# A change to a kernel

A Trainium2 kernel in raw Bass. Each change is traced through the code before it is run; then its result is given, and at the end why.

## The inputs

From the reference program:

~~~python
D_MODEL = 1024
BATCH = 1
SEQ = 512
DEPTH = 4
DEC_BATCH = 8
DEC_SEQ = 8
PAST_LEN = 1024
PAGE_SIZE = 128
N_MIXERS = 3
N_A_LAYERS = (DEPTH + 2) // 3
N_B_LAYERS = (DEPTH + 1) // 3
N_C_LAYERS = DEPTH // 3
A_HEAD = 64
A_HEADS = D_MODEL // A_HEAD
A_DECAY_LORA = 64
A_ICLR_LORA = 64
A_GATE_LORA = 128
A_GN_EPS = 64e-5
A_N_MIX = 6
B_HEAD = 64
B_HEADS = D_MODEL // B_HEAD
Q_BLOCK = 128
C_WIDTH = 3
D_FF = 2816
FFN_WIDTH = 3
RMS_EPS = 1e-6
POOL_NUM = 5
POOL_DEN = 4
kernel_name = "hybrid_rwkv7_fox_shortconv_convffn_step"
~~~

The reference program's inputs, by name, type and shape:

~~~text
x_prompt: float32 [1, 512, 1024]
x_sample: float32 [8, 8, 1024]
state_wkv: float32 [2, 8, 16, 64, 64]
state_shift: float32 [2, 8, 1024]
cache_k: float32 [1, 80, 128, 16, 64]
cache_v: float32 [1, 80, 128, 16, 64]
cache_logf: float32 [1, 80, 128, 16]
state_conv_mix: float32 [1, 8, 2, 1024]
state_conv_ffn: float32 [4, 8, 2, 2816]
page_table: int32 [8, 8]
norm_mix_g: float32 [4, 1024]
norm_ffn_g: float32 [4, 1024]
a_mu: float32 [2, 6, 1024]
a_w_rkv: float32 [2, 3, 1024, 1024]
a_w0: float32 [2, 1024]
a_w1: float32 [2, 1024, 64]
a_w2: float32 [2, 64, 1024]
a_a0: float32 [2, 1024]
a_a1: float32 [2, 1024, 64]
a_a2: float32 [2, 64, 1024]
a_g1: float32 [2, 1024, 128]
a_g2: float32 [2, 128, 1024]
a_k_k: float32 [2, 1024]
a_k_a: float32 [2, 1024]
a_r_k: float32 [2, 16, 64]
a_lnx_g: float32 [2, 1024]
a_lnx_b: float32 [2, 1024]
a_w_out: float32 [2, 1024, 1024]
b_w_in: float32 [1, 1024, 4112]
b_f_bias: float32 [1, 16]
b_q_norm_g: float32 [1, 64]
b_k_norm_g: float32 [1, 64]
b_w_out: float32 [1, 1024, 1024]
c_w_in: float32 [1, 1024, 3072]
c_conv_w: float32 [1, 3, 1024]
c_w_out: float32 [1, 1024, 1024]
f_w_up: float32 [4, 1024, 5632]
f_conv_w: float32 [4, 3, 2816]
f_conv_b: float32 [4, 2816]
f_w_down: float32 [4, 2816, 1024]
~~~

## The kernel

This version passes the check below. Parts that the changes do not touch are left out, as marked.

~~~python
from contextlib import ExitStack
import numpy as np
import concourse.bass as bass
from concourse import mybir
F32 = mybir.dt.float32
F32R = mybir.dt.float32r
I32 = mybir.dt.int32
ALU = mybir.AluOpType
ACT = mybir.ActivationFunctionType
AX = mybir.AxisListType
P = 128
D = 1024
KD = D // P
TP = 512
NS, TS = 8, 8
TSN = NS * TS
T = TP + TSN
# ... lines 18 to 22 left out
CH = 8
# ... lines 24 to 53 left out
def const_columns():
    where, at = {}, 0
    for name, w in (("ones", P), ("ident", P), ("heads", P), ("neg", P), ("identr", P), ("negr", P), ("m8", TSN),
                    ("seq", NS), ("negn", NS * TS), ("qm", TS), ("hs", 30), ("h16", 16), ("s64", TSN), ("hq4", 4),
# ... lines 58 to 61 left out
CONS, NCON = const_columns()
# ... lines 63 to 68 left out
DECAY = float(np.exp(-0.5))
# ... lines 70 to 78 left out
def build_program(nc, I, O, mixers=MIXERS):
# ... lines 80 to 82 left out
    with ctx:
# ... lines 84 to 86 left out
        def sb(name, shape, dt=F32):
            return at(name, shape, dt, m.take(4 * int(np.prod(shape))))
# ... lines 89 to 92 left out
        xh, xl = sb("xh", [KD, T], F32R), sb("xl", [KD, T], F32R)
# ... lines 94 to 96 left out
        ones, ident, heads = (con[:, CONS[k][0]:CONS[k][0] + P] for k in ("ones", "ident", "heads"))
# ... lines 98 to 120 left out
        lf = at("lf", [T], F32, b.take(4 * T))
        nlf = at("nlf", [TP], F32, b.take(4 * TP))
        fq = at("fq", [4, 16], F32, b.take(4 * 64))
        col = at("col", [64], F32, b.take(256))
        pgs = at("pgs", [64], I32, b.take(256))
        KR = 6
        kp = at("kp", [KR, D], F32, b.take(4 * KR * D))
# ... lines 128 to 132 left out
        at_pm = b.take(4 * (8 * P + TSN))
        pm, lfp = at("pm", [8 * P + TSN], F32, at_pm), at("lfp", [8, NS, 16], F32, at_pm)
# ... lines 135 to 143 left out
        vp = at("vp", [KR, D], F32, kv_.take(4 * KR * D))
        ft = at("ft", [8 * P], F32, kv_.take(32 * P))
        vtn = at("vtn", [D], F32, kv_.take(4 * D))
# ... lines 147 to 171 left out
        lora2 = at("lora2", [2 * D], F32, a2.take(8 * D))
# ... lines 173 to 188 left out
        ps = ctx.enter_context(nc.psum_tensor("ps", [P, 8 * 512], F32))
# ... lines 190 to 197 left out
        s_mm = sem("s_mm")
        s_ev = [sem("s_ev0"), sem("s_ev1")]
# ... lines 200 to 208 left out
        (b_hsq, b_hsm, b_hrt, b_hrc, b_hn, b_f, b_ft, b_fe, b_nl, b_pr, b_ms, b_pg, b_lfp, b_out, b_vtp, b_vts,
# ... lines 210 to 224 left out
        plan, c, n = {}, 0, 0
        conv0, hist_of, rows, loads = {}, {}, 0, 0
        NRES = 0
        NCONST = 3
        for layer, (kind, idx) in enumerate(mixers):
            names = []
# ... lines 231 to 237 stand in the diff
                names += [("out", 8, 8)]
            names += [("up", 44, 44), ("down", 24, 8)]
            for name, nch, ntile in names:
                ph = Ph()
                ph.c0, ph.nch, ph.n0, ph.ntile = c, nch, n, ntile
# ... lines 243 to 248 left out
                plan[layer, name] = ph
                c, n = c + nch, n + ntile
        NCHUNK = c
        n_norm, row0, raw_norm, in_place = {}, {}, {}, {}
        q = r0 = 0
        for layer, (kind, _) in enumerate(mixers):
            if kind != "n":
                n_norm[layer, "mix"] = q
                q += 1
                if kind == "a":
                    row0[layer, "mix"] = r0
                    r0 += len(MIX) * KD
                else:
                    raw_norm[layer, "mix"] = len(raw_norm)
            n_norm[layer, "ffn"] = q
            q += 1
            raw_norm[layer, "ffn"] = len(raw_norm)
# ... lines 266 to 271 left out
        def norm_behind(layer, name):
            nxt = (layer, "ffn") if name == "out" else (layer + 1, "mix")
            if nxt not in raw_norm:
                return None
            return PC["gm" if nxt[1] == "mix" else "gf", nxt[0]], raw_norm[nxt]
        def turns(n):
            return n // 2 + 1
        block = ctx.enter_context(nc.Block())
        def weights_in(sp, first, last):
            def load(c, i=0):
                if not isinstance(i, int) or c >= RAWS:
                    sp.wait_ge(s_lo, i * RAWS + c - RAWS + 1)
                src = I["w"][c] if isinstance(i, int) else I["w"][bass.ds(i * RAWS + c, 1)].rearrange("o p c -> p (o c)")
                sp.dma_start(raw[:, c % RAWS], src.rearrange("p (k c) -> p k c", c=P)).then_inc(s_raw[c % RAWS], 16)
# ... lines 286 to 290 left out
            if n > 1:
                with sp.Fori(0, n) as i:
# ... lines 293 to 298 left out
        def split_hi(act, c, i=0, step=0):
# ... lines 300 to 302 left out
            if c >= SPL:
                act.wait_ge(s_mm, i * step + c - SPL + 1)
            act.activation(wh[:, c % SPL], raw[:, c % RAWS], ACT.Copy).then_inc(s_hi, 1)
# ... lines 306 to 311 left out
        def chunk_mm(pe, c, n, rh, rl, k0=0, nk=CH, first=True, last=True, i=0, cstep=0, nstep=0, row_ready=None,
                     row_used=None, between=None):
            pe.wait_ge(s_lo, i * cstep + c + 1)
            if first:
                pe.wait_ge(s_ev[n % 2], i * (nstep // 2) + turns(n))
            for k in range(nk):
                if between is not None and k == nk // 2:
                    between()
                if row_ready is not None:
                    pe.wait_ge(row_ready[0], row_ready[1] + k)
                for a in range(2):
                    out = pst(n % 2, a * HT, (a + 1) * HT)
                    rhs_h, rhs_l = rh[:, k0 + k, a * HT:(a + 1) * HT], rl[:, k0 + k, a * HT:(a + 1) * HT]
                    w_h, w_l = wh[:, c % SPL, k], wl[:, c % SPL, k]
                    pe.matmul(out, w_h, rhs_h, start=(first and k == 0), stop=False)
                    pe.matmul(out, w_h, rhs_l, start=False, stop=False)
                    mm = pe.matmul(out, w_l, rhs_h, start=False, stop=(last and k == nk - 1))
                if row_used is not None and k < nk - 1:
                    mm.then_inc(row_used, 1)
            mm.then_inc(s_mm, 1)
# ... lines 332 to 335 left out
        def norm_act(act, q, to):
            act.activation(warm[:], eps[:], ACT.Sqrt)
            act.wait_ge(s_squ, KD + q * (2 + KD))
            act.activation(to[:], pst(STAT), ACT.Sqrt, bias=eps[:], scale=1.0 / D).then_inc(s_rs, 1)
        def raw_hi(act, g, k, i=0):
# ... lines 341 to 343 left out
            act.activation(xh[:, bass.ds(i * 4 + k, 1)], x[:, bass.ds(i * 4 + k, 1)], ACT.Copy,
                           scale=par[:, bass.ds(i * 4 + gain + k, 1)]).then_inc(s_gh, 1)
        def raw_lo(dve, g, k, i=0):
# ... lines 347 to 350 left out
            dve.scalar_tensor_tensor(xl[:, bass.ds(i * 4 + k, 1)], x[:, bass.ds(i * 4 + k, 1)],
                                     par[:, bass.ds(i * 4 + gain + k, 1)],
                                     xh[:, bass.ds(i * 4 + k, 1)].bitcast(F32), ALU.mult, ALU.subtract)\
# ... lines 354 to 368 left out
        def rounds(eng, n, ph, flat_=False):
            if flat_ or ph.c0 + ph.nch == NCHUNK:
# ... lines 371 to 374 left out
        def res_act(act, ph, per, g=None, place=None):
            r = ph.res
            act.wait_ge(s_squ, squ0(r))
            act.activation(sq[:, 1], x[:, 0], ACT.Copy, scale=0.0).then_inc(s_sq, 1)
            for i in rounds(act, 2, ph, place is not None):
                for j in range(4):
                    for e in range(per - 1):
                        split_hi(act, ph.c0 + per * j + e + 2, i, 4 * per)
# ... lines 383 to 386 left out
                    n = ph.n0 + j
                    act.wait_ge(s_ev[n % 2], i * 2 + turns(n) + 1)
# ... lines 389 to 393 left out
                    split_hi(act, ph.c0 + per * j + per + 1, i, 4 * per)
        def res_dve(dve, ph, per, g=None, place=None):
            for i in rounds(dve, 2, ph, place is not None):
                for j in range(4):
                    for e in range(per - 1):
                        split_lo(dve, ph.c0 + per * j + e + 2, i, 4 * per)
# ... lines 400 to 402 left out
                    n = ph.n0 + j
                    dve.wait_ge(s_mm, i * 4 * per + ph.c0 + per * (j + 1))
                    row = x[:, bass.ds(i * 4 + j, 1)]
                    dve.tensor_tensor(row, row, pst(n % 2).rearrange("p (o t) -> p o t", o=1), ALU.add)\
                        .then_inc(s_ev[n % 2], 1)
                    if g is not None and (place is None or i * 4 + j == KD - 1):
                        raw_lo(dve, g, j, i)
                    split_lo(dve, ph.c0 + per * j + per + 1, i, 4 * per)
        def last_squares(pe, r):
            add_squares(pe, 1, sq0(r) + 1 + KD, stop=True)
        def res_pe(pe, ph, per, rh, rl, ready, row_ready=None, g=None, place=None):
# ... lines 414 to 418 left out
            for i in rounds(pe, 2, ph, place is not None):
                for j in range(4):
                    used = s_gu if place is not None and i * 4 + j == KD - 1 else None
                    for e, (k0, nk) in enumerate(parts):
                        chunk_mm(pe, ph.c0 + per * j + e, ph.n0 + j, rh, rl, k0, nk, e == 0, e == per - 1,
# ... lines 424 to 431 left out
        def first_chunk(pe, c, n, q, e):
            chunk_mm(pe, c, n, xh, xl, row_ready=(s_gl, KD * e + 1), between=lambda: last_squares(pe, q - 1))
# ... lines 434 to 441 left out
        def up_act(act, layer):
            ph = plan[layer, "up"]
            fb, fw, up = PC["fb", layer], PC["fw", layer], conv0[layer, "up"]
            with act.Fori(0, KF // 2) as i:
                for u in range(2):
                    c, n, p = ph.c0 + 2 * u, ph.n0 + 2 * u, up + u
                    split_hi(act, c + 2, i, 4)
                    act.wait_ge(s_ev[n % 2], i * 2 + turns(n) + 1)
# ... lines 450 to 455 left out
                    act.wait_ge(s_ev[(n + 1) % 2], i * 2 + turns(n + 1) + 1)
                    act.activation(hh[:, bass.ds(i * 2 + u, 1)], one(hf[:]), ACT.Copy).then_inc(s_hh, 1)
        def up_dve(dve, layer):
            ph = plan[layer, "up"]
            fw, up = PC["fw", layer], conv0[layer, "up"]
            with dve.Fori(0, KF // 2) as i:
                for u in range(2):
                    c, n, p = ph.c0 + 2 * u, ph.n0 + 2 * u, up + u
                    dve.wait_ge(s_mm, i * 4 + c + 1)
                    dve.wait_ge(s_pad, i * 2 + p + 1)
                    by_norm(dve, lambda part: hist(gate[:, u], part), lambda part: tok(pst(n % 2), part), rstd[:])\
                        .then_inc(s_ev[n % 2], 1)
# ... lines 468 to 479 left out
                    dve.wait_ge(s_mm, i * 4 + c + 2)
                    dve.wait_ge(s_sr, i * 2 + p + 1)
                    dve.tensor_tensor(tok(hf[:], 0), hist(conv[:, u], 0), tok(pst((n + 1) % 2), 0), ALU.mult)
                    dve.tensor_tensor(tok(hf[:], 1), hist(conv[:, u], 1), tok(pst((n + 1) % 2), 1),
                                      ALU.mult).then_inc(s_ev[(n + 1) % 2], 1)
# ... lines 485 to 489 left out
        def conv_pool(pool, layer, name, e):
            ph, r0, load = plan[layer, name], conv0[layer, name], hist_of[layer, name]
# ... lines 492 to 496 left out
            with pool.Fori(0, (KF if name == "up" else KD) // 2) as i:
                for u in range(2):
                    n, r = ph.n0 + per * u + per - 2, r0 + u
# ... lines 500 to 505 left out
                    pool.wait_ge(s_ev[n % 2], i * per + turns(n) + 1)
# ... lines 507 to 510 left out
        def convmix_act(act, layer):
            ph, fw, r0 = plan[layer, "in"], PC["cw", 0], conv0[layer, "in"]
            with act.Fori(0, 2) as i:
                for j in range(4):
                    c, n, r, u = ph.c0 + 3 * j, ph.n0 + 3 * j, r0 + j, j % 2
                    split_hi(act, c + 2, i, 12)
                    split_hi(act, c + 3, i, 12)
                    act.wait_ge(s_ev[(n + 1) % 2], i * 6 + turns(n + 1) + 1)
                    act.activation(conv[:, u, 2:GW], gate[:, u, 0:GW - 2], ACT.Copy,
                                   scale=par[:, bass.ds(i * 4 + fw + j, 1)]).then_inc(s_t0, 1)
                    split_hi(act, c + 4, i, 12)
                    act.wait_ge(s_ev[(n + 2) % 2], i * 6 + turns(n + 2) + 1)
                    act.activation(hh[:, bass.ds(i * 4 + j, 1)], one(hf[:]), ACT.Copy).then_inc(s_hh, 1)
        def convmix_dve(dve, layer):
            ph, fw, r0 = plan[layer, "in"], PC["cw", 0], conv0[layer, "in"]
            with dve.Fori(0, 2) as i:
                for j in range(4):
                    c, n, r, u = ph.c0 + 3 * j, ph.n0 + 3 * j, r0 + j, j % 2
                    dve.wait_ge(s_mm, i * 12 + c + 1)
                    dve.tensor_tensor(sq[:, u], pst(n % 2), rs2[:], ALU.mult).then_inc(s_ev[n % 2], 1)
                    split_lo(dve, c + 2, i, 12)
                    dve.wait_ge(s_mm, i * 12 + c + 2)
                    dve.wait_ge(s_pad, i * 4 + r + 1)
                    dve.wait_ge(s_ev[n % 2], i * 6 + turns(n) + 1)
# ... lines 535 to 537 left out
                    mul.then_inc(s_ev[(n + 1) % 2], 1)
# ... lines 539 to 550 left out
                    dve.wait_ge(s_mm, i * 12 + c + 3)
# ... lines 552 to 555 left out
                    mul.then_inc(s_ev[(n + 2) % 2], 1)
# ... lines 557 to 560 left out
        def rows_pe(pe, ph, q, e, per):
            for c in range(per):
                if c == 0:
                    first_chunk(pe, ph.c0, ph.n0, q, e)
                else:
                    chunk_mm(pe, ph.c0 + c, ph.n0 + c, xh, xl)
            with pe.Fori(0, ph.nch // per - 1) as i:
                for c in range(per, 2 * per):
                    chunk_mm(pe, ph.c0 + c, ph.n0 + c, xh, xl, i=i, cstep=per, nstep=per)
        def bank(n, w=512):
            return ps[:, n * 512:n * 512 + w]
# ... lines 572 to 574 left out
        def a_norm_act(act, layer, j):
            q = n_norm[layer, "mix"]
            act.activation(warm[:], eps[:], ACT.Sqrt)
            act.wait_ge(s_squ, KD + q * (2 + KD))
            act.activation(rstd[:], pst(STAT), ACT.Sqrt, bias=eps[:], scale=1.0 / D).then_inc(s_rs, 1)
# ... lines 580 to 589 left out
        def a_norm_dve(dve, layer, j):
            q, col_ = n_norm[layer, "mix"], PC["gm", layer]
# ... lines 592 to 609 left out
        def mix_rows_dve(dve, layer, j, n):
            r0 = row0[layer, "mix"] + n * KD
            def lo(k):
                dve.wait_ge(s_xh, r0 + k + 1)
                dve.tensor_tensor(xl[:, k], xt[:, k % 2], xh[:, k].bitcast(F32), ALU.subtract).then_inc(s_xl, 1)
# ... lines 615 to 623 left out
        def mix_rows_act(act, layer, j, n):
            r0 = row0[layer, "mix"] + n * KD
            for k in range(KD):
# ... lines 627 to 629 left out
                elif n:
                    before = plan[layer, MIX[n - 1][0]]
                    act.wait_ge(s_mm, before.c0 + before.nch)
                act.activation(xh[:, k], xt[:, k % 2], ACT.Copy).then_inc(s_xh, 1)
        def mixes(eng, layer, j, mix_rows, chunk):
            mix_rows(eng, layer, j, 0)
            for n, (name, _) in enumerate(MIX):
                ph = plan[layer, name]
# ... lines 638 to 641 left out
        def mix_chunk_dve(dve, ph, n, name, k):
            split_lo(dve, ph.c0 + k + 2)
        def mix_chunk_act(act, ph, n, name, k):
            m_ = ph.n0 + k
            split_hi(act, ph.c0 + k + 2)
            act.wait_ge(s_mm, ph.c0 + k + 1)
# ... lines 648 to 651 left out
            elif name == "a1":
                op = act.activation(la[64:P], pst(m_ % 2)[64:P], ACT.Copy)
            else:
                op = act.activation(rkv[:, n * KD + k], pst(m_ % 2), ACT.Copy)
            op.then_inc(s_ev[m_ % 2], 1)
        def mix_pe(pe, layer, n):
            ph = plan[layer, MIX[n][0]]
# ... lines 659 to 882 left out
        def inv_act(act, B, k, part):
# ... lines 884 to 890 left out
            act.activation(flat(sl[to][:]), bank(bk), ACT.Copy).then_inc(a_e, 1)
# ... lines 892 to 950 left out
        def chain_act(act, B, g, part):
            sl, n = slots[B.s], B.tile(NCK, g + 1)
            if part == 0:
                act.wait_ge(a_cx, n)
                act.activation(xb[:], bank(5, CT), ACT.Copy).then_inc(a_xe, 1)
            if part == 1:
                act.wait_ge(a_cu, n)
                act.activation(ust[:], bank(6, CT), ACT.Copy).then_inc(a_ue, 1)
            if part == 2:
                act.wait_ge(a_cs2, n)
                to = sst[:, (g + 1) % 2:(g + 1) % 2 + 1] if g < NCK - 1 else wkvo[:, B.at(0)]
                act.activation(to, bank(5)[:, CT:2 * CT].unsqueeze(1), ACT.Copy, scale=sl["p"][:, g, CT - 1:CT])\
                    .then_inc(a_s, 1)
                if g == NCK - 1:
                    act.wait_ge(a_co, n)
                    act.activation(B.row(rkv, 0), bank(4).rearrange("p (c t) -> p c t", t=CT), ACT.Copy)\
# ... lines 967 to 1059 left out
        def seq_act(act, j, B):
            for n in range(2):
                act.wait_ge(a_qx, 2 * j + n + 1)
                act.activation(xtq[:, 0, 4 * n:4 * n + 4], pair_cols(n, 0), ACT.Copy).then_inc(a_qxt, 1)
            act.wait_ge(a_qU, j + 1)
            act.activation(flat(usq[:, 0]), bank(3), ACT.Copy).then_inc(a_qus, 1)
            act.wait_ge(a_qo, j + 1)
            for n in range(2):
                oe = act.activation(rkv[:, 4 * n:4 * n + 4, TP:T], pair_cols(n, 1), ACT.Copy)
# ... lines 1069 to 1094 left out
        def gn_pe(pe, j):
# ... lines 1096 to 1112 left out
            for n in range(KD):
# ... lines 1114 to 1116 left out
                for a_ in range(2):
                    mm = pe.matmul(pst(2 + n % 2, a_ * HT, (a_ + 1) * HT), lora2[:, D + n * P:D + (n + 1) * P],
                                   sg[:, a_ * HT:(a_ + 1) * HT], start=True, stop=True)
                mm.then_inc(a_gr, 1)
        def gn_act(act, j):
            g = KD * j
            act.wait_ge(a_g, j + 1)
            act.activation(mean16[0:16], pst(3)[0:16], ACT.Copy, scale=1.0 / 64).then_inc(a_gm, 1)
# ... lines 1125 to 1131 left out
            for n in range(KD):
                act.wait_ge(a_gd, 3 * (g + n + 1))
                act.activation(xh[:, n], rkv[:, n], ACT.Copy).then_inc(a_gx, 1)
        def gn_dve(dve, j):
            g = KD * j
            dve.wait_ge(a_g, j + 1)
            dve.tensor_copy(spread16[0:16], ident[0:16, 0:16].unsqueeze(2).to_broadcast([16, 16, 64]))\
# ... lines 1139 to 1144 left out
            def lo(n):
                dve.wait_ge(a_gx, g + n + 1)
                dve.tensor_tensor(xl[:, n], rkv[:, n], xh[:, n].bitcast(F32), ALU.subtract).then_inc(a_gl, 1)
# ... lines 1148 to 1161 left out
        def a_pe(pe, layer, j):
            for n in range(len(MIX)):
                mix_pe(pe, layer, n)
            for n in range(2):
                last = plan[layer, MIX[-1][0]].n0 - n
                pe.wait_ge(s_ev[last % 2], turns(last) + 1)
            rwkv(pe, j, inv_pe, chain_pe, prep_pe, seq_pe)
            gn_pe(pe, j)
            res_pe(pe, plan[layer, "out"], 1, xh, xl, None, (a_gl, KD * j + 1), norm_behind(layer, "out"),
                   in_place[layer])
        def a_act(act, layer, j):
# ... lines 1173 to 1188 left out
            res_act(act, plan[layer, "out"], 1, norm_behind(layer, "out"), in_place[layer])
        def a_dve(dve, layer, j):
            a_norm_dve(dve, layer, j)
            mixes(dve, layer, j, mix_rows_dve, mix_chunk_dve)
            dve.wait_ge(s_mm, plan[layer, MIX[-1][0]].c0 + 1)
            rwkv(dve, j, inv_dve, no_chain, prep_dve, seq_dve)
            gn_dve(dve, j)
            res_dve(dve, plan[layer, "out"], 1, norm_behind(layer, "out"), in_place[layer])
        def a_pool(pool, layer, j):
            pool.wait_ge(s_mm, plan[layer, MIX[-1][0]].c0 + 1)
            pool.wait_ge(a_ld, 64 * (j + 1))
            rwkv(pool, j, inv_pool, no_chain, prep_pool, seq_pool)
        NQ = 2 * KD
        def proj_act(act, layer):
            ph = plan[layer, "qkvg"]
            for u in range(NQ):
                c, n = ph.c0 + 2 * u, ph.n0 + 2 * u
                split_hi(act, c + 2)
                act.wait_ge(s_ev[n % 2], turns(n) + 1)
                act.activation(qn[:, u % 2], qk[:, u], ACT.Square).then_inc(b_hsq, 1)
                split_hi(act, c + 3)
                act.wait_ge(b_hsm, u + 1)
# ... lines 1211 to 1216 stand in the diff
        def proj_dve(dve, layer):
            ph = plan[layer, "qkvg"]
            def head_norm(u):
                g = qg8[:] if u < KD else par[:, PC["kg", 0]:PC["kg", 0] + 1]
                dve.wait_ge(b_hrt, u + 1)
                dve.reciprocal(rn[:, u % 2], rn[:, u % 2]).then_inc(b_hrc, 1)
                dve.wait_ge(b_hrc, u + 1)
                dve.scalar_tensor_tensor(qk[:, u], qk[:, u], g, rn[:, u % 2], ALU.mult, ALU.mult).then_inc(b_hn, 1)
            for u in range(NQ):
                c, n = ph.c0 + 2 * u, ph.n0 + 2 * u
                dve.wait_ge(s_mm, c + 1)
                dve.tensor_tensor(qk[:, u], pst(n % 2), rstdb[:], ALU.mult).then_inc(s_ev[n % 2], 1)
# ... lines 1229 to 1231 left out
                dve.wait_ge(s_mm, c + 2)
                dve.tensor_tensor(vg[:, u], pst((n + 1) % 2), rstdb[:], ALU.mult).then_inc(s_ev[(n + 1) % 2], 1)
                split_lo(dve, c + 3)
            head_norm(NQ - 1)
        def proj_pe(pe, layer):
# ... lines 1237 to 1247 stand in the diff
                for a in range(2):
                    mm = pe.matmul(pst(3, a * HT, (a + 1) * HT), heads, qn[:, u % 2, a * HT:(a + 1) * HT],
                                   start=True, stop=True)
                mm.then_inc(b_hsm, 1)
        def forget_act(act, layer):
            ph = plan[layer, "f"]
            split_hi(act, ph.c0 + 2)
            t = qn[0:16, 0]
            act.wait_ge(s_ev[ph.n0 % 2], turns(ph.n0) + 1)
            act.activation(lf[0:16], lf[0:16], ACT.Identity,
                           bias=par[0:16, PC["fbias", 0]:PC["fbias", 0] + 1]).then_inc(b_f, 1)
            act.wait_ge(b_f, 1)
            act.activation(t, lf[0:16], ACT.Abs).then_inc(b_f, 1)
            act.wait_ge(b_f, 2)
# ... lines 1262 to 1271 stand in the diff
            dve.tensor_tensor(lf[0:16], pst(ph.n0 % 2)[0:16], rstdb[0:16], ALU.mult).then_inc(s_ev[ph.n0 % 2], 1)
            split_lo(dve, ph.c0 + 2)
            dve.memset(nlf[:], 0.0)
            dve.memset(rn[0:16, 0], 1.0).then_inc(b_pr, 1)
            dve.wait_ge(b_f, 4)
            dve.scalar_tensor_tensor(lf[0:16], lf[0:16], 0.0, qn[0:16, 0], ALU.min, ALU.subtract).then_inc(b_pr, 1)
# ... lines 1278 to 1294 stand in the diff
            return U // 4, ORDER[U % 4]
        def ccol(k):
            return con[:, CONS[k][0]:CONS[k][0] + CONS[k][1]]
        def ucol(U, k):
            at_ = 8 * (U % 2) + 2 * k
            return col[:, at_:at_ + 2]
# ... lines 1301 to 1306 left out
        def load_weights(sp, c):
            sp.wait_ge(s_lo, c - RAWS + 1)
            sp.dma_start(raw[:, c % RAWS], I["w"][c].rearrange("p (k c) -> p k c", c=P)).then_inc(s_raw[c % RAWS], 16)
        def page_of(sp, s, p):
            k = s * 8 + p
            return bass.ds(sp.value_load(pgs[0:1, k:k + 1], min_val=0, max_val=I["cache_v"].shape[0] - 1), 1)
        def load_pair(sp, s, g, dst, src, sems, used):
            n = 4 * s + g
            if n >= KR // 2:
                sp.wait_ge(used, n - KR // 2 + 1)
            for e in range(2):
                at_ = 2 * (n % (KR // 2)) + e
                sp.dma_start(dst[:, at_:at_ + 1], src[page_of(sp, s, 2 * g + e)].rearrange("o p d -> p o d"))\
                    .then_inc(sems[at_], 16)
        def load_keys(sp, s, g):
            load_pair(sp, s, g, kp, I["cache_k"].rearrange("g p k r -> g p (k r)"), b_kd, b_ks)
        def load_values(sp, s, g):
            load_pair(sp, s, g, vp, I["cache_v"], b_vd, b_vu)
# ... lines 1325 to 1331 stand in the diff
            for c in range(first + RAWS, last):
                load_weights(sp, c)
                for k in range(k, min(k + 5, 8 * NS)):
                    sp.dma_start(lfp[:, k % 8, k // 8], I["cache_logf"][page_of(sp, k // 8, k % 8)]
                                 .rearrange("o r h -> r (o h)")).then_inc(b_lfp, 16)
                k = min(k + 1, 8 * NS)
# ... lines 1338 to 1344 stand in the diff
                    if what == "k" and t < NS and 4 * t + g >= KR // 2:
                        load_keys(sp, t, g)
                    if what == "v" and t >= 0:
                        load_values(sp, t, g)
            return last
        def prompt_scores(pe, U):
            i, n = unit_of(U)
            nk = (n + 1) * P
            if U == 0:
                pe.wait_ge(b_nl, 1)
# ... lines 1355 to 1358 left out
            for e in range(2):
                for h, r in enumerate(half):
                    pick, neg = ("ident", "neg") if e == h else ("identr", "negr")
                    pe.matmul(bank(h)[:, nk - P:nk], ccol(pick)[r], ccol(neg)[r], start=False, stop=False)
            for h, r in enumerate(half):
                k = 64 * h + 2 * i + h
                mm = pe.matmul(bank(h, nk), ident[r, k:k + 1].to_broadcast([64, P]), nlf[r, 0:nk], start=False, stop=True)
            mm.then_inc(b_s, 1)
        def prompt_turn(pe, U, h):
# ... lines 1368 to 1371 left out
            for m in range(n + 1):
                mm = pe.transpose(bank(2)[:, m * P:(m + 1) * P], sc[:, U % 2, h, m * P:(m + 1) * P], ident)
            mm.then_inc(b_tp, 1)
        def turn_values(pe, i):
            pe.wait_ge(b_pt, 8 * i + 2 if i == 0 else 8 * i)
            for n in range(4):
                mm = pe.transpose(bank(2)[:, n * P:(n + 1) * P], vg[:, i, n * P:(n + 1) * P], ident)
# ... lines 1379 to 1410 left out
        def sample_new_keys(pe, s):
            pe.wait_ge(b_pts, 3 * s + 3)
            for b_ in range(2):
                for a_ in range(4):
                    n = 2 * a_ + b_
                    pe.matmul(bank(7, TSN)[quad(a_)], qz[:, n], qk[:, KD + n, TP:T], start=(b_ == 0), stop=False,
                              skip_group_check=True)
            for a_ in range(4):
                mm = pe.matmul(bank(7, TSN)[quad(a_)], flat3(nfn)[:, quad(a_)], ident[:, 0:TSN],
                               start=False, stop=True, skip_group_check=True)
            mm.then_inc(b_nc, 1)
        def sample_turn(pe, s, r):
# ... lines 1423 to 1425 left out
            if r < 2:
                for p in range(4):
                    at_ = (4 * r + p) * P
                    mm = pe.transpose(bank(7)[:, p * P:(p + 1) * P], pm[:, at_:at_ + P], ident)
            else:
                mm = pe.transpose(bank(7)[0:TSN, 0:P], pm[:, 8 * P:8 * P + TSN], ident)
# ... lines 1432 to 1450 left out
                               start=False, stop=True, skip_group_check=True)
            mm.then_inc(b_vs, 1)
        def sample_gather(pe, s):
            pe.wait_ge(b_pn, s + 2)
            out = bank(4)[:, 256:320].rearrange("p (a b q) -> p b a q", b=2, q=TS)
            for b_ in range(2):
                mm = pe.matmul(out[:, b_], om[:, 2 * b_:2 * b_ + 2].rearrange("p j c -> p (j c)"),
                               ccol("qa").rearrange("p (a q) -> p a q", q=TS), start=True, stop=True)
            mm.then_inc(b_stp, 1)
        def fox_pe(pe):
            pe.wait_ge(b_lfp, 16 * 64)
            for p in range(8):
                mm = pe.transpose(bank(5 + p // 4)[:, p % 4 * P:(p % 4 + 1) * P],
                                  lfp[:, p].rearrange("p s h -> p (s h)"), ident)
                if p % 4 == 3:
                    mm.then_inc(b_pre, 1)
            turn_values(pe, 0)
            prompt_scores(pe, 0)
            pe.wait_ge(b_fe, 2)
            pe.wait_ge(b_ff, 4)
            pe.matmul(bank(4)[0:TSN, 128:144], ccol("m8")[0:TSN], col[0:TSN, 32:48], start=True, stop=False)
            pe.matmul(bank(4)[0:TSN, 128:144], ccol("s64"), hsel[:], start=False, stop=True).then_inc(b_pre, 1)
            for n in range(KD):
                mm = pe.transpose(ps[0:TSN, 2560 + n * P:2560 + (n + 1) * P], vg[:, n, TP:T], ident)
            mm.then_inc(b_pre, 1)
            pe.wait_ge(b_zn, 2)
            pe.matmul(bank(4)[:, 160:168], zn[0:TSN].rearrange("p a b -> p (a b)"), ccol("seq")[0:TSN],
# ... lines 1478 to 1480 left out
            for i in range(NS + 1):
# ... lines 1482 to 1512 left out
                for u in range(4):
# ... lines 1514 to 1520 left out
                        prompt_turn(pe, U, 1)
                    b_piece(u)
                    if U < NU:
                        prompt_values(pe, U)
                        if u == 3 and i + 1 < KD:
                            turn_values(pe, i + 1)
            sample_gather(pe, NS - 1)
        def fox_act(act):
            act.dma_start(O["logf"], lf[0:16]).then_inc(b_out, 16)
            act.dma_start(O["k"], qk[:, KD:]).then_inc(b_out, 16)
            act.dma_start(O["v"], vg[:, 0:KD]).then_inc(b_out, 16)
            def values(i):
                act.wait_ge(b_vtp, i + 1)
                act.activation(vts_of(i).rearrange("p a b -> p (a b)"), bank(2), ACT.Copy).then_inc(b_vts, 1)
            def exp(U, h):
                _, n = unit_of(U)
# ... lines 1537 to 1542 left out
            def turn(U, h):
                _, n = unit_of(U)
                act.wait_ge(b_tp, 2 * U + h + 1)
                act.activation(pt[:, h, 0:n + 1].rearrange("p a b -> p (a b)"), bank(2, (n + 1) * P), ACT.Copy)\
                    .then_inc(b_pt, 1)
            def sample_exp(s):
                act.wait_ge(b_nb, s + 1)
                act.activation(pm[:], ps[:, 2560:2560 + 8 * P + TSN], ACT.Exp, bias=col[:, 49:50],
                               accum_out=col[:, 50:51]).then_inc(b_sex, 1)
            def sample_turn_act(s, r):
                act.wait_ge(b_ptp, 3 * s + r + 1)
                if r < 2:
                    op = act.activation(pts[:, 4 * r:4 * r + 4].rearrange("p a b -> p (a b)"), bank(7), ACT.Copy)
                else:
                    op = act.activation(pts[0:TSN, 8], bank(7, P)[0:TSN], ACT.Copy)
# ... lines 1558 to 1562 left out
            act.activation(vtn[0:TSN], ps[0:TSN, 2560:2560 + D], ACT.Copy).then_inc(b_f, 1)
# ... lines 1564 to 1583 left out
            for k in range(KD):
                act.activation(xh[:, k], qk[:, k], ACT.Copy).then_inc(b_oxh, 1)
        def fox_dve(dve):
# ... lines 1587 to 1598 left out
            def sample_newest():
                dve.wait_ge(b_pre, 3)
                dve.tensor_copy(fn[0:TSN], bank(4)[0:TSN, 128:144]).then_inc(b_zn, 1)
                dve.wait_ge(b_zn, 1)
                dve.tensor_tensor(zn[0:TSN], fn[0:TSN].unsqueeze(2).to_broadcast([TSN, 16, TS]),
                                  ccol("qm")[0:TSN].unsqueeze(1).to_broadcast([TSN, 16, TS]), ALU.mult)\
# ... lines 1605 to 1628 left out
            def queries(s):
# ... lines 1630 to 1639 left out
                c0 = CONS["negn"][0] + s * TS
                dve.tensor_tensor(nfn[0:TSN], con[0:TSN, c0:c0 + TS].unsqueeze(1).to_broadcast([TSN, 16, TS]),
                                  fn[0:TSN].unsqueeze(2).to_broadcast([TSN, 16, TS]), ALU.subtract).then_inc(b_qb, 1)
            def sample_max(s):
                dve.wait_ge(b_nc, s + 1)
                dve.wait_ge(b_ks, 4 * s + 4)
                dve.tensor_reduce(col[:, 48:49], ps[:, 2560:2560 + 8 * P + TSN], AX.X, ALU.max, negate=True)\
                    .then_inc(b_nx, 1)
                dve.wait_ge(b_nx, 2 * s + 1)
                dve.tensor_tensor(col[:, 52:53], col[:, 48:49], fqn[:, s:s + 1], ALU.subtract).then_inc(b_nx, 1)
                dve.wait_ge(b_nx, 2 * s + 2)
                dve.tensor_tensor(col[:, 49:50], col[:, 52:53], fqn[:, s:s + 1], ALU.add).then_inc(b_nb, 1)
            def sample_sum(s):
                dve.wait_ge(b_sex, s + 2)
                dve.reciprocal(col[:, 51:52], col[:, 50:51]).then_inc(b_src, 1)
            def sample_normal(s):
# ... lines 1656 to 1659 left out
                dve.scalar_tensor_tensor(om[:], bank(4, 256).rearrange("p (j c) -> p j c", c=64), col[:, 51:52],
# ... lines 1661 to 1690 left out
                        normal(U + 1)
                    if u == 0 and s >= 1:
                        sample_gate(s - 1)
            sample_normal(NS - 1)
            sample_gate(NS - 1)
            for k in range(KD):
# ... lines 1697 to 1703 stand in the diff
            pool.wait_ge(b_ms, 2)
            pool.memset(nfn[64:P], 0.0).then_inc(b_ms, 1)
            pool.wait_ge(b_ms, 3)
            pool.memset(qz[:], 0.0).then_inc(b_ms, 1)
            pool.wait_ge(b_ms, 4)
            for s in range(NS):
# ... lines 1710 to 1712 left out
                pool.tensor_copy(sel[:], ident[:, 16 * s:16 * s + 16].unsqueeze(2).to_broadcast([P, 16, TS]))\
                    .then_inc(b_sl, 1)
        @block.sync
        def _(sp):
            done = 0
            for layer, (kind, idx) in enumerate(mixers):
                if kind == "b":
                    done = fox_sp(sp, layer, done)
            weights_in(sp, done, NCHUNK)
        @block.tensor
        def _(pe):
            pe.wait_ge(s_const, 16 * NCONST)
            for k in range(KD):
                add_squares(pe, k % 2, k + 1, start=(k == 0), stop=(k == KD - 1))
            for layer, (kind, idx) in enumerate(mixers):
# ... lines 1728 to 1735 stand in the diff
                if kind == "c":
                    rows_pe(pe, plan[layer, "in"], n_norm[layer, "mix"], raw_norm[layer, "mix"], 12)
                    res_pe(pe, plan[layer, "out"], 1, hh, hl,
                           (s_hl, conv0[layer, "in"] + KD), g=norm_behind(layer, "out"))
                rows_pe(pe, plan[layer, "up"], n_norm[layer, "ffn"], raw_norm[layer, "ffn"], 4)
                res_pe(pe, plan[layer, "down"], len(down_chunks()), hh, hl,
                       (s_hl, conv0[layer, "up"] + KF), g=norm_behind(layer, "down"))
# ... lines 1743 to 1750 left out
        def _(act):
# ... lines 1752 to 1759 left out
            act.wait_ge(s_ev[0], 1)
            act.wait_ge(s_const, 16 * NCONST)
            for layer, (kind, idx) in enumerate(mixers):
                if kind in "ab" and hist_done(layer):
                    act.wait_ge(s_co, 16 * hist_done(layer))
                if kind == "a":
# ... lines 1766 to 1773 stand in the diff
                    history_in(act, layer, "in", I["conv_mix"])
                    norm_act(act, n_norm[layer, "mix"], rstd)
                    convmix_act(act, layer)
                    history_out(act, layer, "in", O["conv_mix"])
                    res_act(act, plan[layer, "out"], 1, norm_behind(layer, "out"))
                history_in(act, layer, "up", I["conv_ffn"][layer])
                norm_act(act, n_norm[layer, "ffn"], rstd)
                up_act(act, layer)
                history_out(act, layer, "up", O["conv_ffn"][layer])
                res_act(act, plan[layer, "down"], len(down_chunks()), norm_behind(layer, "down"))
            last = plan[depth - 1, "down"]
            for n in range(last.n0 + KD - 2, last.n0 + KD):
                act.wait_ge(s_ev[n % 2], turns(n) + 1)
# ... lines 1787 to 1792 left out
        def _(dve):
            dve.memset(gneps[:], GN_EPS)
            dve.memset(eps[:], RMS_EPS)
            for b in range(2):
                dve.memset(free[:, 2 * b:2 * b + 1], 0.0).then_inc(s_ev[b], 1)
# ... lines 1798 to 1801 left out
            dve.wait_ge(s_const, 16 * NCONST)
            dve.tensor_scalar(qg8[:], par[:, PC["qg", 0]:PC["qg", 0] + 1], 64.0 ** -0.5, None, ALU.mult)
            split_lo(dve, 0)
            split_lo(dve, 1)
            for layer, (kind, idx) in enumerate(mixers):
                if kind == "a":
# ... lines 1808 to 1815 stand in the diff
                    norm_dve(dve, n_norm[layer, "mix"], rstd)
                    dve.tensor_tensor(rs2[:], rstd[:], rstd[:], ALU.mult).then_inc(s_r2, 1)
                    dve.wait_ge(s_r2, 1)
                    convmix_dve(dve, layer)
                    res_dve(dve, plan[layer, "out"], 1, norm_behind(layer, "out"))
                norm_dve(dve, n_norm[layer, "ffn"], rstd)
                up_dve(dve, layer)
                res_dve(dve, plan[layer, "down"], len(down_chunks()), norm_behind(layer, "down"))
        @block.gpsimd
        def _(pool):
            for layer, (kind, idx) in enumerate(mixers):
# ... lines 1827 to 1830 left out
                if kind == "c":
                    conv_pool(pool, layer, "in", raw_norm[layer, "mix"])
                conv_pool(pool, layer, "up", raw_norm[layer, "ffn"])
def rows(a):
    a = np.asarray(a)
    return np.ascontiguousarray(a.T.reshape(-1, P, a.shape[0]).transpose(1, 0, 2))
def unrows(a):
    return np.ascontiguousarray(a.transpose(1, 0, 2).reshape(-1, a.shape[2]).T)
def cols(v):
    return np.asarray(v).reshape(-1, P).T
def tiles(w):
    k, m = w.shape
    return np.asarray(w).reshape(k // P, P, m // P, P).transpose(2, 1, 0, 3)
def pack(a):
    w = np.zeros((sum(KINDS[k] + FFN_CHUNKS for k, _ in MIXERS), P, CH, P), np.float32)
    at = 0
    def put(*chunks):
        nonlocal at
        for c in chunks:
            w[at, :, 0:c.shape[1]] = c
            at += 1
    for layer, (kind, j) in enumerate(MIXERS):
        if kind == "a":
            for n in range(3):
                put(*tiles(a["a_w_rkv"][j, n]))
            put(*tiles(a["a_g1"][j]))
            lora = tiles(np.concatenate([a["a_w1"][j], a["a_a1"][j]], 1))
# ... lines 1858 to 1867 stand in the diff
            for n in range(KD):
                put(t[KD + n], t[2 * KD + n], t[n])
            put(*tiles(a["c_w_out"][j]))
        t = tiles(a["f_w_up"][layer])
        for n in range(KF):
            put(t[n], t[KF + n])
        t = tiles(a["f_w_down"][layer])
        for n in range(KD):
            put(*[t[n][:, k:k + nk] for k, nk in down_chunks()])
    where, npar = params()
    par = np.zeros((P, npar), np.float32)
# ... lines 1879 to 1881 left out
    for layer in range(DEPTH):
# ... lines 1883 to 1891 left out
    for name, v in (("qg", "b_q_norm_g"), ("kg", "b_k_norm_g")):
        put_par(name, 0, np.tile(a[v][0], 2))
    par[0:16, where["fbias", 0]] = np.asarray(a["b_f_bias"][0])
    x = np.concatenate([a["x_prompt"].reshape(TP, D), a["x_sample"].reshape(TSN, D)])
    return dict(
        masks=masks(),
        lora2=np.stack([np.concatenate([np.concatenate([a["a_w2"][j], a["a_a2"][j]]), a["a_g2"][j]], 1)
                        for j in range(2)]),
        shift=np.stack([rows(v) for v in np.asarray(a["state_shift"])]),
        wkv=np.ascontiguousarray(np.asarray(a["state_wkv"]).reshape(2, NS, KD, 2, 64, 64)
                                 .transpose(0, 3, 5, 2, 1, 4).reshape(2, P, KD, NS, 64)),
        pages=np.asarray(a["page_table"]).reshape(1, -1),
        cache_k=np.ascontiguousarray(np.asarray(a["cache_k"][0]).reshape(-1, P, KD, P).transpose(0, 3, 2, 1)),
        cache_v=np.asarray(a["cache_v"][0]).reshape(-1, P, D), cache_logf=np.asarray(a["cache_logf"][0]),
        x=rows(x), w=w.reshape(-1, P, CH * P), params=par, consts=constants(),
        conv_ffn=np.stack([rows(c.reshape(2 * NS, FF)) for c in np.asarray(a["state_conv_ffn"])]),
        conv_mix=rows(np.asarray(a["state_conv_mix"]).reshape(2 * NS, D)),
    )
def constants():
    c = np.zeros((P, NCON), np.float32)
    p, f = np.arange(P)[:, None], np.arange(P)[None, :]
    tok, tok2, q = np.arange(P)[:, None], np.arange(TSN)[None, :], np.arange(TS)[None, :]
    values = dict(
        ones=np.ones((P, P)), ident=p == f,
        heads=p // 64 == f // 64,
        neg=np.where(f > p, NEG, 0),
        identr=(p + 64) % P == f,
        negr=np.where(f > (p + 64) % P, NEG, 0),
        m8=(p // TS == tok2 // TS) & (p <= tok2),
        seq=p // TS == f[:, 0:NS],
        negn=np.where((p // TS == tok2 // TS) & (p % TS <= tok2 % TS), 0, NEG),
        qm=p % TS == q,
        h16=p % 16 == f[:, 0:16],
        s64=p // 16 == f[:, 0:TSN] // TS,
# ... lines 1926 to 1933 left out
def masks():
    c = np.zeros((P, NMASK), np.float32)
    t, u = np.arange(P)[:, None] % CT, np.arange(CT)[None, :]
    values = dict(ist=t == u, seqm=t // TS == np.arange(NS)[None, :])
    for n, block, chunk in ((0, SB, CT), (1, TS, TS)):
        near, within = t // block == u // block, t // chunk == u // chunk
        values |= {f"d{n}": (t > u) & near, f"dt{n}": (u > t) & near, f"ak{n}": (u > t) & within,
                   f"r{n}": (t <= u) & within,
                   f"scan{n}": np.broadcast_to(np.arange(TP) % chunk != 0, (P, TP))}
# ... lines 1943 to 1947 left out
def outputs():
    return dict(x=((P, KD, T), "float32"), conv_ffn=((DEPTH, P, KF, 2 + 2 * NS), "float32"),
                conv_mix=((P, KD, 2 + 2 * NS), "float32"), k=((P, KD, T), "float32"), v=((P, KD, T), "float32"),
                logf=((16, T), "float32"), shift=((2, P, KD, 1 + NS), "float32"), wkvp=((2, P, KD, 64), "float32"),
                wkvs=((2, P, KD, NS, 64), "float32"))
# ... lines 1953 to 1957 left out
def kernel(**inputs):
# ... lines 1959 to 1961 left out
    arrays = pack({k: np.asarray(v) for k, v in inputs.items()})
    ins = {k: nc.dram_tensor(f"in_{k}", a.shape, mybir.dt.from_np(a.dtype), kind="ExternalInput").ap()
           for k, a in arrays.items()}
    outs = {k: nc.dram_tensor(f"out_{k}", shape, mybir.dt.from_np(np.dtype(dt)), kind="ExternalOutput").ap()
# ... lines 1966 to 1975 left out
    shift = np.stack([unrows(s) for s in r["shift"]])
    wkvp = r["wkvp"].reshape(2, 2, 64, KD, 64).transpose(0, 3, 1, 4, 2).reshape(2, 1, 2 * KD, 64, 64)
    wkvs = r["wkvs"].reshape(2, 2, 64, KD, NS, 64).transpose(0, 4, 3, 1, 5, 2).reshape(2, NS, 2 * KD, 64, 64)
    def heads(a):
        return np.ascontiguousarray(a.reshape(a.shape[:-1] + (16, 64))[None])
    return tuple(np.ascontiguousarray(o) for o in (
        xp, xs, wkvp, shift[:, 0:1], wkvs, shift[:, 1:], heads(kp), heads(vp), fp[None], heads(ks), heads(vs),
        fs[None], mp[None], ms[None], np.stack(cp), np.stack(cs)))
~~~

## The check

Each version is built for the chip and then run in the instruction-level simulator with its race detector on. The run must end, and the outputs must be finite and agree with the reference within bounds. A version can fail by a data race, a semaphore race, a deadlock, NaN or inf, wrong values, a read of memory that it has not written, or a refusal by the build. The simulator fills memory that was never written with NaN and refuses most reads of bytes that still belong to an earlier tile.

## Change 1, to the kernel above

~~~diff
--- before.py
+++ after.py
@@ -231,7 +231,7 @@
             if kind == "a":
                 names += [("r", 8, 8), ("k", 8, 8), ("v", 8, 8), ("g1", 1, 1), ("w1", 1, 1), ("a1", 1, 1)]
             elif kind == "b":
-                names += [("qkvg", 32, 32), ("f", 1, 1)]
+                names += [("f", 1, 1), ("qkvg", 32, 32)]
             elif kind == "c":
                 names += [("in", 24, 24)]
             if kind != "n":
@@ -1211,6 +1211,8 @@
                 if u >= 2:
                     act.wait_ge(b_hn, u - 1)
                 act.activation(rn[:, u % 2], pst(3), ACT.Sqrt, bias=eps[:], scale=1.0 / 64).then_inc(b_hrt, 1)
+                if u == 2:
+                    forget_out(act)
                 if u >= KD:
                     act.wait_ge(s_ev[(n + 1) % 2], turns(n + 1) + 1)
                     act.activation(vg[:, u], vg[:, u], ACT.Sigmoid)
@@ -1237,11 +1239,10 @@
             ph = plan[layer, "qkvg"]
             for u in range(NQ):
                 c, n = ph.c0 + 2 * u, ph.n0 + 2 * u
-                if u == 0:
-                    first_chunk(pe, c, n, n_norm[layer, "mix"], raw_norm[layer, "mix"])
-                else:
-                    chunk_mm(pe, c, n, xh, xl)
+                chunk_mm(pe, c, n, xh, xl)
                 chunk_mm(pe, c + 1, n + 1, xh, xl)
+                if u == 2:
+                    forget_turn(pe)
                 pe.wait_ge(b_hsq, u + 1)
                 if u:
                     pe.wait_ge(b_hrt, u)
@@ -1262,10 +1263,12 @@
             act.activation(t, t, ACT.Exp, scale=-1.0).then_inc(b_f, 1)
             act.wait_ge(b_f, 3)
             act.activation(t, t, ACT.Ln, bias=1.0).then_inc(b_f, 1)
+        def forget_out(act):
             act.wait_ge(b_ft, 5)
+            act.activation(col[0:TSN, 32:48], bank(4)[0:TSN, 64:80], ACT.Copy).then_inc(b_fe, 1)
             act.activation(fq[:].rearrange("p a b -> p (a b)"), bank(4, 64), ACT.Copy, scale=-1.0).then_inc(b_fe, 1)
             act.wait_ge(b_ft, 6)
-            act.activation(nlf[64:80], bank(7)[64:80], ACT.Copy).then_inc(b_nl, 1)
+            act.activation(nlf[64:80], bank(5)[64:80], ACT.Copy).then_inc(b_nl, 1)
         def forget_dve(dve, layer):
             ph = plan[layer, "f"]
             dve.wait_ge(s_mm, ph.c0 + 1)
@@ -1278,17 +1281,16 @@
             dve.wait_ge(b_pr, 2)
             dve.tensor_tensor_scan(nlf[0:16], rn[0:16, 0, 0:TP], lf[0:16, 0:TP], 0.0, ALU.mult, ALU.subtract)\
                 .then_inc(b_pr, 1)
-            dve.wait_ge(b_ft, 5)
-            dve.tensor_copy(col[0:TSN, 32:48], bank(3)[0:TSN, 0:16]).then_inc(b_fe, 1)
         def forget_pe(pe, layer):
             ph = plan[layer, "f"]
-            chunk_mm(pe, ph.c0, ph.n0, xh, xl)
+            first_chunk(pe, ph.c0, ph.n0, n_norm[layer, "mix"], raw_norm[layer, "mix"])
+        def forget_turn(pe):
             pe.wait_ge(b_pr, 3)
             for n in range(4):
                 pe.transpose(bank(4)[:, 16 * n:16 * n + 16], nlf[0:16, n * P:(n + 1) * P],
                              ident[0:16, 0:16]).then_inc(b_ft, 1)
-            pe.transpose(bank(3)[0:TSN, 0:16], lf[0:16, TP:T], ident[0:16, 0:16]).then_inc(b_ft, 1)
-            pe.matmul(bank(7)[64:80], ident[0:16, 0:16], nlf[0:16], start=True, stop=True).then_inc(b_ft, 1)
+            pe.transpose(bank(4)[0:TSN, 64:80], lf[0:16, TP:T], ident[0:16, 0:16]).then_inc(b_ft, 1)
+            pe.matmul(bank(5)[64:80], ident[0:16, 0:16], nlf[0:16], start=True, stop=True).then_inc(b_ft, 1)
         NU = 4 * KD
         ORDER = [0, 1, 2, 3]
         def unit_of(U):
@@ -1325,7 +1327,7 @@
         def fox_sp(sp, layer, done):
             first, last = plan[layer, "qkvg"].c0 + 2 * KD, plan[layer, "out"].c0 + SPL + RAWS
             weights_in(sp, done, first + RAWS)
-            sp.wait_ge(s_mm, plan[layer, "qkvg"].c0 + 1)
+            sp.wait_ge(s_mm, plan[layer, "f"].c0 + 1)
             sp.dma_start(pgs[0:1], I["pages"]).then_inc(b_pg, 16)
             sp.wait_ge(b_pg, 16)
             k = 0
@@ -1338,7 +1340,7 @@
                 if c == last - 9:
                     for g in range(KR // 2):
                         load_keys(sp, 0, g)
-            sp.wait_ge(s_mm, plan[layer, "f"].c0 + 1)
+            sp.wait_ge(s_mm, plan[layer, "qkvg"].c0 + 4 * KD)
             for s in range(NS + 1):
                 for what, t, g in (("k", s, 0), ("v", s - 1, 0), ("k", s, 1), ("v", s - 1, 1), ("k", s, 2),
                                    ("v", s - 1, 2), ("v", s - 1, 3), ("k", s, 3)):
@@ -1697,7 +1699,7 @@
                 dve.wait_ge(b_oxh, k + 1)
                 dve.tensor_tensor(xl[:, k], qk[:, k], xh[:, k].bitcast(F32), ALU.subtract).then_inc(b_oxl, 1)
         def fox_pool(pool, layer):
-            pool.wait_ge(s_mm, plan[layer, "f"].c0 + 1)
+            pool.wait_ge(s_mm, plan[layer, "qkvg"].c0 + 4 * KD)
             pool.memset(vtn[64:P], 0.0).then_inc(b_ms, 1)
             pool.wait_ge(b_ms, 1)
             pool.memset(pts[64:P, 8], 0.0).then_inc(b_ms, 1)
@@ -1728,8 +1730,8 @@
                 if kind == "a":
                     a_pe(pe, layer, idx)
                 if kind == "b":
+                    forget_pe(pe, layer)
                     proj_pe(pe, layer)
-                    forget_pe(pe, layer)
                     fox_pe(pe)
                     res_pe(pe, plan[layer, "out"], 1, xh, xl, None, (b_oxl, 1), norm_behind(layer, "out"),
                            in_place[layer])
@@ -1766,8 +1768,8 @@
                     a_act(act, layer, idx)
                 if kind == "b":
                     norm_act(act, n_norm[layer, "mix"], rstdb)
+                    forget_act(act, layer)
                     proj_act(act, layer)
-                    forget_act(act, layer)
                     fox_act(act)
                     res_act(act, plan[layer, "out"], 1, norm_behind(layer, "out"), in_place[layer])
                 if kind == "c":
@@ -1808,8 +1810,8 @@
                     a_dve(dve, layer, idx)
                 if kind == "b":
                     norm_dve(dve, n_norm[layer, "mix"], rstdb)
+                    forget_dve(dve, layer)
                     proj_dve(dve, layer)
-                    forget_dve(dve, layer)
                     fox_dve(dve)
                     res_dve(dve, plan[layer, "out"], 1, norm_behind(layer, "out"), in_place[layer])
                 if kind == "c":
@@ -1858,10 +1860,10 @@
             put(*lora, *lora)
             put(*tiles(a["a_w_out"][j]))
         elif kind == "b":
+            put(*tiles(np.concatenate([a["b_w_in"][j, :, 4 * D:], np.zeros((D, P - 16), np.float32)], 1)))
             t = tiles(a["b_w_in"][j, :, 0:4 * D])
             for n in range(2 * KD):
                 put(t[n], t[2 * KD + n])
-            put(*tiles(np.concatenate([a["b_w_in"][j, :, 4 * D:], np.zeros((D, P - 16), np.float32)], 1)))
             put(*tiles(a["b_w_out"][j]))
         else:
             t = tiles(a["c_w_in"][j])
~~~

### Trace

1. The diff, in order.
- Plan: "f" (1 chunk, 1 tile) now precedes "qkvg" (32 and 32).
- `proj_act`: `forget_out(act)` at u == 2, after the Sqrt out of `pst(3)` into `rn`.
- `proj_pe`: the `first_chunk` case is gone, and `forget_turn(pe)` is added at u == 2.
- `forget_act` is split. `forget_out` copies bank 4 columns 64:80 to `col[0:TSN, 32:48]`, bank 4 to `fq`, and bank 5 to `nlf[64:80]`; semaphores b_ft, b_fe, b_nl.
- `forget_dve` loses its b_ft wait and its `col` copy.
- `forget_pe` becomes `first_chunk`. `forget_turn` holds the transposes, with bank 3 moved to bank 4 and bank 7 to bank 5.
- `fox_sp`: the pages wait is on f.c0 + 1, and the later wait is on qkvg.c0 + 4*KD. `fox_pool` waits on the latter too.
- The PE, ACT and DVE bodies call forget before proj. `pack` puts the f chunk first.

2. Chunk numbering. Let F be f.c0. Then qkvg.c0 = F+1 and out.c0 = F+33, as before. `pack` writes f, then 32 chunks, then out, which matches. The old pages wait was qkvg.c0+1 = F+1, and the new one is the same number. The old late wait was f.c0+1 = F+33, and the new one is F+1+32 = F+33. These thresholds agree.

3. Splits. Chunks F and F+1 are split before the layer. `forget_act` splits F+2; proj at u = 0 splits F+3 and F+4; at u = 15 c = F+31, giving F+33 and F+34. `res_act` goes on at out.c0+2 = F+35. There is no gap and no repeat.

4. Tiles. Layer 0 takes 27+8+44+8 = 87 tiles, so f.n0 = 87 and qkvg.n0 = 88. All waits use n % 2 and turns(n), so the parity flip is carried. At u = 15 the v/g tile is 119, in `pst(1)`.

5. Page loads. `first` is qkvg.c0 + 16, one higher, so the loop has one trip fewer: 16 + SPL. Each trip loads five of the 64 logf pieces, so 13 trips are enough. The last group goes with c = first+RAWS+12, behind s_lo >= first+13 = F+30. That is a split made around u = 13.

6. Does the early scan lose its ones in `rn[0:16, 0]`, or `t` in `qn[0:16, 0]`? DVE runs all of `forget_dve` before it writes `qk[:, 0]` and increments s_ev. ACT's Square into `qn[:, 0]` waits `turns(n) + 1` on that increment, and its write of `rn[:, 0]` is behind b_hsm, which is behind b_hsq. ACT has a semaphore wait here on a later instruction of DVE's FIFO queue. The reuse is ordered.

7. Do the transposes hit live statistics? `forget_turn` waits b_pr >= 3. DVE's third increment follows `norm_dve`, which needs the root that ACT took from `pst(STAT)`. Banks 4 and 5 are past that read. In `forget_out`, ACT reads bank 4 after b_ft 5 while PE may still write bank 5, which is another bank. b_fe still reaches 2, both increments now from ACT. At u = 2 ACT waits b_ft after giving b_hrt 3, and PE issues `forget_turn` before its b_hsq 3 wait, so no cycle forms.

8. Which ordering did the old tail of the projection supply? Old `forget_pe` waited b_pr 3 after `proj_pe`, and DVE gave that only after `head_norm(NQ - 1)`, which had waited b_hrt 16. So before `fox_pe`, PE knew that ACT's sixteenth read of `pst(3)` was done. Now b_pr 3 is met before the projection has really begun. In `proj_pe` the remaining wait is `pe.wait_ge(b_hrt, u)`, whose last value is 15. PE then issues the u = 15 heads matmuls (b_hsm 16) and enters `fox_pe`.

9. `fox_pe` first does `pe.wait_ge(b_lfp, 16 * 64)`, then transposes into `bank(5 + p // 4)`, so p = 4..7 write bank 6. Is bank 6 part of `pst(3)`? The definition of `pst` is left out, but four regions of 576 fp32 columns are written in halves of 288, and a matmul may target one bank only. Eight banks over four regions give two each, so `pst(3)` takes 6 and 7. ACT's read is `act.activation(rn[:, u % 2], pst(3), ACT.Sqrt...)` at u = 15, after b_hsm 16. The only wait between PE and its write is b_lfp, which by step 5 hangs on splits from about u = 13 and on page DMAs. Nothing there covers b_hrt 16. The write and the read of bank 6 are unordered, and the PSUM page calls such an overlap a collision.

10. ACT's own side: `fox_act` issues `act.dma_start(O["k"], qk[:, KD:])` second, right after the `O["logf"]` DMA. The old program reached it after b_ft 6, which implied b_pr 3 and hence `head_norm(15)`. In the new program ACT's last acts at u = 15 are the Sqrt giving b_hrt 16, the wait for s_ev of tile 119, and the Sigmoid on `vg[:, 15]`. DVE gives that s_ev before `head_norm(NQ - 1)`, which rewrites `qk[:, 15]` in place and increments b_hn to 16. ACT waits only `b_hn, u - 1` = 14. The DMA therefore reads row 15 while DVE may still be normalising it. No printed line separates them.

11. The remaining consumer is `prompt_scores` at U == 0, which waits b_nl 1. That is now met at u = 2 and says nothing of the projection's later writes of `qk` or later reads of the score banks. Lines 1355 to 1358 are left out, so whether another wait helps there stays open. The DMA and the bank 6 transposes come earlier, and their surroundings are printed.

12. Weighing. Numbering, packing, splits and the moved banks hold. The move took away the join at the end of the projection, and two pairs are left without order: the output DMA of `qk[:, 15]` against `head_norm(15)`, and PE's bank 6 transposes against ACT's last `pst(3)` read. Both lack an edge on every schedule, so the race detector should stop first on one of them. Wrong values in the k output would be only a consequence. The forecast is a data race.

Verdict before the run: it fails with a data race (chance of passing: 4 in 100).

### Result

The version failed with a data race.

~~~text
PsumBankConflict: PSUM bank conflict (core 0): DVE READ(ps) and the earlier PE WRITE(ps) both use PSUM bank 2, partitions 0-31, and nothing orders them: the earlier instruction is PE instruction #10924 and engine DVE is only synchronized with PE instructions through #10910.
Prior Instruction I-12643 :  PE Matmult out=[dt.float32@ps_set+1408:[[4096, 128], [1, 128]]] in=[dt.float32@con_55_set+128:[[1058, 128], [1, 128]], dt.float32@vg_74_set+384:[[9216, 128], [1, 128]]] start_tensor_calc=True stop_tensor_calc=True is_transpose=True tile_size=(128, 128) tile_position=(0, 0)  update:S[b_vtp]++1
Current Instruction I-32612 : DVE TensorTensor wait:S[s_mm]>=136 out=[dt.float32@vg_74_set+8640:[[9216, 128], [1, 576]]] in=[dt.float32@ps_set+1248:[[4096, 128], [1, 576]], dt.float32@rstdb_83_set:[[576, 128], [1, 576]]] op=AluOpType.mult  update:S[s_ev1]++1
~~~

## Trying a fix

Step 8's lost join, on a third pair: PE's `turn_values(pe, 0)` writes bank 2 (ps+1408) while DVE's u = 15 read of `pst(1)` (ps+1248, S[s_mm]>=136) is pending. PE needs b_hn 16, after that read and, through b_hrt, ACT's; step 10's DMA needs it too.

~~~diff
--- before.py
+++ after.py
@@ -1461,4 +1461,5 @@
             mm.then_inc(b_stp, 1)
         def fox_pe(pe):
+            pe.wait_ge(b_hn, NQ)
             pe.wait_ge(b_lfp, 16 * 64)
             for p in range(8):
@@ -1530,4 +1531,5 @@
         def fox_act(act):
             act.dma_start(O["logf"], lf[0:16]).then_inc(b_out, 16)
+            act.wait_ge(b_hn, NQ)
             act.dma_start(O["k"], qk[:, KD:]).then_inc(b_out, 16)
             act.dma_start(O["v"], vg[:, 0:KD]).then_inc(b_out, 16)
~~~

DVE gives b_hn 16 in `head_norm(NQ - 1)`, after its last PSUM reads and after b_hrt 16, so PE and the DMA are both ordered. No cycle forms: that increment needs only b_hsm 16, b_hrt 16 and splits already issued before the new waits. The remaining risk is a left-out consumer in `fox_dve` or Pool, whose s_mm wait now precedes the last heads matmul, that leaned on the old tail. Chance of passing: 83 in 100.

The patched version passed the check.

The run confirms the two waits together; neither was tested alone, and the patched version was not run on a chip. The patch cures the fault, with more order than this pair needs: "PE needs b_hn 16" is too strong, since `s_ev` of tile 119 orders bank 2 and b_hrt 16 orders bank 6; the left-out lines are not checked against those weaker waits. It gives up overlap of `head_norm(15)` with PE's first transposes. "needs only" omits DVE's s_mm waits and b_hrc 16.

## Why change 1 failed

Before the change, `forget_pe` followed `proj_pe`, and its b_pr 3 came from DVE after all of `proj_dve`, so it also proved the projection's reads done. Change 1 meets that wait at u == 2 and puts no other at the end of the projection. The message's rule decides: accesses by two engines to one bank and the same partitions need an order. The Trainium skill's "PSUM — Partial Sum Buffer" says the hardware does not arbitrate an overlap; a chip whose timing lets the two meet is harmed (not run), and a transpose that lands before the read overwrites the part of the tile that lies in bank 2.

The trace in hindsight. The forecast of a data race was right, and step 8 decided it, though the reported pair was not named. Step 11 is false in "The remaining consumer is `prompt_scores`": `turn_values(pe, 0)` stands before it and writes bank 2. Step 12's "two pairs are left without order" is false: the message shows another, against tile 119, which step 4 had placed in `pst(1)`. Its "the race detector should stop first on one of them" is false too: it stopped on this third pair. Step 9 inferred the left-out layout of `pst`; the message's column 1248 with width 576 fits its two banks per region. The `qk[:, 15]` fault follows from the printed lines, and the bank 6 fault from them and that layout; neither is in a message. The patched version's two waits close both.

To carry over. When a block with a cross-engine wait moves ahead of a stage, list everything that wait also proved finished at its old place, then check each later use of those banks and buffers, DMA reads included, beginning with every PSUM write of the next stage.
